# A change to a kernel

A Trainium2 kernel in Tile. Each change is traced through the code before it is run; then its result is given, and at the end why.

## The reference

~~~python
import numpy as np
def setup_inputs():
    batch, seq, heads, dim = (16, 512, 16, 64)
    return {'x': np.random.randn(batch, seq, heads, dim).astype(np.float32), 'cos': np.random.randn(seq, dim // 2).astype(np.float32), 'sin': np.random.randn(seq, dim // 2).astype(np.float32)}
def reference(x: np.ndarray, cos: np.ndarray, sin: np.ndarray) -> np.ndarray:
    batch, seq, heads, dim = x.shape
    half_dim = dim // 2
    x1, x2 = (x[..., :half_dim].copy(), x[..., half_dim:].copy())
    cos = cos[None, :, None, :].copy()
    sin = sin[None, :, None, :].copy()
    rotated_first = x1[..., :half_dim // 2] * cos[..., :half_dim // 2] - x1[..., half_dim // 2:] * sin[..., :half_dim // 2]
    rotated_second = x1[..., :half_dim // 2] * sin[..., :half_dim // 2] + x1[..., half_dim // 2:] * cos[..., :half_dim // 2]
    return np.concatenate([rotated_first, rotated_second, x2], axis=-1).astype(np.float32)
import numpy as _np_drawn
_drawn = setup_inputs
def setup_inputs():
    _np_drawn.random.seed(70126179)
    return _drawn()
~~~

## The kernel

This version passes the check below.

~~~python
from contextlib import ExitStack
import concourse.bass as bass
import concourse.tile as tile
from concourse import bass_utils, mybir
from concourse._compat import with_exitstack
@with_exitstack
def kernel_body(
    ctx: ExitStack,
    tc: tile.TileContext,
    x: bass.AP,
    cos: bass.AP,
    sin: bass.AP,
    out: bass.AP,
):
    nc = tc.nc
    fp32 = mybir.dt.float32
    P = 128
    B, S, H, D = x.shape
    Q = D // 4
    HF = D // 2
    K = 16
    T = B * S // (P * K)
    PB = S // K
    REP = P // PB
    R = H * D
    NS = 3
    KC = K // 2
    KM = 13
    xf = x.rearrange("b s h d -> (b s h d)").rearrange("(t p f) -> t p f", t=T, p=P)
    of = out.rearrange("b s h d -> (b s h d)").rearrange("(t p f) -> t p f", t=T, p=P)
    cosf = cos.rearrange("(p k) j -> p (k j)", k=K)
    sinf = sin.rearrange("(p k) j -> p (k j)", k=K)
    const_pool = ctx.enter_context(tc.tile_pool(name="const", bufs=1))
    b_pool = ctx.enter_context(tc.tile_pool(name="bp", bufs=1, space=bass.MemoryType.PSUM))
    ring = const_pool.tile([P, NS, K, H, D], fp32)
    stage = const_pool.tile([P, 2, K, HF], fp32)
    spun = const_pool.tile([P, 2 * K, Q], fp32)
    packed = const_pool.tile([PB, 2 * K, Q], fp32)
    table = const_pool.tile([P, 2, K, 2, Q], fp32)
    def rows(t, lo, hi):
        return ring[:, t % NS, lo:hi].rearrange("p k h d -> p (k h d)")
    def load(t, lo=0, hi=K):
        return nc.sync.dma_start(out=rows(t, lo, hi), in_=xf[t, :, lo * R : hi * R])
    def store(t, lo=0, hi=K, queue=nc.sync):
        return queue.dma_start(out=of[t, :, lo * R : hi * R], in_=rows(t, lo, hi))
    nc.vector.memset(stage[:, :, :, 0:Q], 0.0)
    spread = stage.rearrange("(j b) t k i -> j b t (k i)", b=REP)
    nc.gpsimd.dma_start(out=spread[:, 0, 0], in_=cosf)
    nc.gpsimd.dma_start(out=spread[:, 0, 1], in_=sinf)
    load(0)
    load(1)
    load(2, 0, KC)
    PQ = PB // REP
    nc.vector.stream_shuffle(
        out=spun[:],
        in_=stage.rearrange("p t k j -> p (t k) j")[:, :, 0:Q],
        mask=[j % PQ * REP for j in range(PB)],
    )
    for q in reversed(range(REP)):
        n = PQ * (q + 1)
        nc.vector.tensor_copy(out=packed[0:n], in_=spun[q * PB : q * PB + n])
    for r in range(REP):
        nc.vector.tensor_copy(
            out=table[r * PB : (r + 1) * PB].rearrange("p t k c j -> p (t k) c j"),
            in_=packed.unsqueeze(2).to_broadcast((PB, 2 * K, 2, Q)),
        )
    C = table[:, 0].rearrange("p k c j -> p k (c j)")
    Sn = table[:, 1].rearrange("p k c j -> p k (c j)")
    def rotate(t, lo, hi):
        x1 = ring[:, t % NS, lo:hi, :, 0:HF]
        c = C[:, lo:hi].unsqueeze(2).to_broadcast((P, hi - lo, H, HF))
        s = Sn[:, lo:hi].unsqueeze(2).to_broadcast((P, hi - lo, H, HF))
        b_full = b_pool.tile([P, KC, H, HF], fp32, name="b_t")
        b_t = b_full[:, 0 : hi - lo]
        nc.vector.tensor_mul(out=b_t, in0=x1, in1=s)
        nc.vector.tensor_mul(out=x1, in0=x1, in1=c)
        nc.vector.tensor_sub(
            out=x1[:, :, :, 0:Q], in0=x1[:, :, :, 0:Q], in1=b_t[:, :, :, Q:HF]
        )
        return nc.vector.tensor_add(
            out=x1[:, :, :, Q:HF], in0=x1[:, :, :, Q:HF], in1=b_t[:, :, :, 0:Q]
        )
    rotate(0, 0, KC)
    rotate(0, KC, K)
    store(0)
    load(2, KC, K)
    load(3)
    rotate(1, 0, KC)
    rotate(1, KC, K)
    behind_loads = store(1)
    rotate(2, 0, KC)
    near = rotate(2, KC, KM)
    rotate(2, KM, K)
    store(2, queue=nc.gpsimd)
    tc.add_manual_dep(
        behind_loads.ins,
        near.ins.name,
        mybir.DependencyInfo(mybir.DependencyClass.Sync, mybir.DependencyReason.DATA),
        reason="the store follows the loads at the DMA engines",
    )
    rotate(3, 0, KC)
    rotate(3, KC, K)
    store(3)
_INS = ['x', 'cos', 'sin']
_OUTS = [((16, 512, 16, 64), 'float32')]
def kernel(**inputs):
    import numpy as _np
    import concourse.bacc as _bacc
    import concourse.tile as _tile
    from concourse import mybir as _mybir
    from concourse.bass_utils import run_bass_kernel_spmd as _run
    nc = _bacc.Bacc("TRN2", target_bir_lowering=False, num_devices=1)
    arrays, args = {}, []
    for name in _INS:
        a = _np.ascontiguousarray(inputs[name])
        if a.dtype.kind in "iu":
            a = a.astype(_np.int64)
        arrays[f"in_{name}_dram"] = a
        args.append(nc.dram_tensor(f"in_{name}_dram", a.shape, _mybir.dt.from_np(a.dtype), kind="ExternalInput").ap())
    for i, (shape, dtype) in enumerate(_OUTS):
        dt = _mybir.dt.from_np(_np.dtype(dtype))
        args.append(nc.dram_tensor(f"out_{i}_dram", shape, dt, kind="ExternalOutput").ap())
    with _tile.TileContext(nc) as tc:
        kernel_body(tc, *args)
    r = _run(nc, [arrays], core_ids=[0])
    got = tuple(r.results[0][f"out_{i}_dram"] for i in range(len(_OUTS)))
    return got[0]
~~~

## The check

Each version is built for the chip and then run in the instruction-level simulator with its race detector on. The run must end, and the outputs must be finite and agree with the reference within bounds. A version can fail by a data race, a semaphore race, a deadlock, NaN or inf, wrong values, a read of memory that it has not written, or a refusal by the build. The simulator fills memory that was never written with NaN and refuses most reads of bytes that still belong to an earlier tile. Tile gives a tile its slot at its first write; tiles of one tag take their slots in the order in which the code first writes them, while other ready work may be reordered; a deadlock over slots is found when the kernel is built. The race detector takes semaphore waits and drains, with what follows from them, as order. Queue order serves between TensorE's matmuls and transposes, except in the row-tile case below; on another engine it does not order a compute instruction's write after an earlier compute instruction's read, whatever the distance. It also counts as data races, when nothing orders them, two engines on one PSUM bank and 32-partition quadrant, reads included; two matmuls from different row tiles of one tiling mode into one bank and quadrant; and two Pool instructions in which different Q7 cores both read or both write the same 16 partitions, the cores being counted from each operand's start partition. A wait on an engine's compute instruction covers its earlier compute instructions. Most reads of SBUF or PSUM bytes last written under another tensor's name are refused, padding included.

## Change 1, to the kernel above

~~~diff
--- before.py
+++ after.py
@@ -43,10 +43,9 @@
         return nc.sync.dma_start(out=rows(t, lo, hi), in_=xf[t, :, lo * R : hi * R])
     def store(t, lo=0, hi=K, queue=nc.sync):
         return queue.dma_start(out=of[t, :, lo * R : hi * R], in_=rows(t, lo, hi))
-    nc.vector.memset(stage[:, :, :, 0:Q], 0.0)
     spread = stage.rearrange("(j b) t k i -> j b t (k i)", b=REP)
-    nc.gpsimd.dma_start(out=spread[:, 0, 0], in_=cosf)
-    nc.gpsimd.dma_start(out=spread[:, 0, 1], in_=sinf)
+    nc.scalar.dma_start(out=spread[:, 0, 0], in_=cosf)
+    nc.scalar.dma_start(out=spread[:, 0, 1], in_=sinf)
     load(0)
     load(1)
     load(2, 0, KC)
~~~

### Trace

1. The diff has one hunk with two edits.
   - Removed: `nc.vector.memset(stage[:, :, :, 0:Q], 0.0)`, a VectorE write of the SBUF tile `stage`, columns 0..15 of each 32-wide group, on all 128 partitions.
   - Altered: the two loads of `cosf` and `sinf` into `spread[:, 0, 0]` and `spread[:, 0, 1]` move from the `nc.gpsimd` queue to `nc.scalar`. No shape, tag, pool or PSUM tile changes.

2. Constants: B=16, S=512, H=16, D=64, so Q=16, HF=32, K=16, T=4, PB=32, REP=4, PQ=8, KC=8. `stage` is [128, 2, 16, 32] fp32. `cosf` and `sinf` are [32, 512].

3. Is the new queue legal? The Trainium skill's DMA page ties casting and accumulation to the GpSimd queue, and allows plain copies from SP and ACT. Both sides here are fp32 and nothing accumulates. The SBUF side has dim 0 of 32 entries stepping four partitions, then 512 contiguous elements, and no later dim steps partitions. Each load is 32 runs of 2 KiB, far below the per-engine descriptor limit. The queue move closes as legal.

4. Is order lost by the move? `stage` now has two writers, DMAs to disjoint bytes: t=0 is the first 512 elements of a partition, t=1 the next 512. The only reader is `stream_shuffle`, which depends on both through the tile's tracked accesses, so semaphore waits are generated. The removed memset took with it the write-after-write wait of the DMAs on VectorE; no other access needed that wait. No race appears.

5. Which bytes of `stage` are written now? `spread = stage.rearrange("(j b) t k i -> j b t (k i)", b=REP)` maps partition p = 4j + b. Index b=0 leaves p = 0, 4, 8, ..., 64, ..., 124. First trip j=0 writes partition 0, middle j=16 writes partition 64, last j=31 writes partition 124. Partitions 1, 2, 3, 5, ..., 125, 126, 127 (96 of 128) get nothing from either load. Before the change the memset supplied columns 0:16 there.

6. Which bytes does the shuffle read? Its operand is `stage.rearrange("p t k j -> p (t k) j")[:, :, 0:Q]`, that is [128, 32, 16]: every partition, exactly the columns the memset covered. So on 96 partitions the operand names bytes that no instruction has written.

7. Do those bytes reach a result? The mask `[j % PQ * REP for j in range(PB)]` is 0, 4, ..., 28 repeated four times. Within each 32-partition group, output lane j takes input lane 4·(j mod 8). For group 0 the sources are 0..28; for group 2, 64..92; for group 3, 96..124. All are multiples of four, hence loaded. `spun` therefore holds only finite values on all 128 partitions.

8. Downstream values: the loop with q=3 copies `spun[96:128]` to `packed[0:32]`, q=2 copies 24 rows, q=1 copies 16, q=0 copies 8. The surviving rows 8q..8q+7 hold source partitions 32q + 4m, which carry table rows 8q + m. For q=2, m=3 this is partition 76, j=19, row 19. `table` and the rotations are as intended, so a wrong-value or NaN-output suspicion closes.

9. Does selection by the mask excuse the read itself? The instruction's input access pattern has 128 partitions and streams all of them; the mask is applied after the lanes are read. The Trainium skill's VectorE page lists the shuffle as a mode of a reshape unit ahead of the crossbar, which permutes 32 lanes already fetched. The check counts a read of memory that the kernel has not written as a failure, and the unselected lanes hold the simulator's NaN fill. Nothing else writes those partitions of `stage` before the shuffle, on any schedule. This stays open as a fault.

10. Remaining places: `load(0)`, `load(1)` and the half `load(2, 0, KC)` write `ring`, untouched by the edit. `store(2, queue=nc.gpsimd)` and the manual dependency from `near` to `behind_loads` are unchanged and involve no `stage` access. No deadlock follows from removing a writer.

11. Weighing: the queue move is sound and the numbers would come out right, because the mask picks only loaded lanes. The fault is the 96 partitions of `stage` that the shuffle's operand covers without a prior write, met on every schedule at the shuffle. The forecast is a refusal for reading never-written memory; the residual chance of a pass rests on only the selected lanes being counted as read.

Verdict before the run: it reads memory that it has not written, or goes out of bounds (chance of passing: 23 in 100).

### Result

The version read memory that it had not written, or went out of bounds.

~~~text
RuntimeError: Attempt to read data for sbuf tensor stage_62 (id: 7) accessed memory that's partially uninitialized
~~~

## Trying a fix

Step 9 found this fault. The message's `stage_62` (id 7) is the tile `stage`, and "partially uninitialized" fits the 96 of 128 partitions that lost their only writer with the removed `memset`. That line is the fault and must return; the move to `nc.scalar` stays.

~~~diff
--- before.py
+++ after.py
@@ -44,4 +44,5 @@
     def store(t, lo=0, hi=K, queue=nc.sync):
         return queue.dma_start(out=of[t, :, lo * R : hi * R], in_=rows(t, lo, hi))
+    nc.vector.memset(stage[:, :, :, 0:Q], 0.0)
     spread = stage.rearrange("(j b) t k i -> j b t (k i)", b=REP)
     nc.scalar.dma_start(out=spread[:, 0, 0], in_=cosf)
~~~

The memset covers columns 0:16 of every group on all 128 partitions, exactly what `stream_shuffle` reads, so no unwritten byte remains in its operand. The two loads on `nc.scalar` overlap the memset and must land after it; Tile tracks that write-after-write pair and makes the queue wait. No tile or space total changes. The remaining risk is a second fault from the new queue that the first one hid, which looks small. Chance of passing: 95 in 100.

The patched version passed the check.

The run confirms that filling columns 0:Q of `stage` removes the refusal, and that the two loads pass on `nc.scalar` with the memset ahead of them; the patched version was not run on a chip. The patch cures the fault, since every byte of the shuffle's operand now has a writer. It gives up the removal half of the change: the loads wait for VectorE again.

## Why change 1 failed

The deciding rule comes from the check and the message: every byte of the operand counts as read, whichever lanes the mask selects. Before the change the memset met it, filling every partition before the loads overwrote every fourth one. Since the mask takes only loaded lanes, the memset alters no result, and a chip would likely compute the same output without it (not run).

The trace in hindsight. Steps 5, 6 and 9 decided it. Recounted, the lane sources of step 7 and the example of step 8 (partition 76, j=19, row 19) hold. Step 9 went from the skill's pre-crossbar reshape unit to the claim that the mask applies after the lanes are read; that part was inference. The first result settles the doubt kept in step 11: the whole operand counts as read. The failing run's message said nothing of the queue move of step 3; the patched version keeps that move and passed.

To carry over. When a memset that looks redundant is removed, compare the bytes that the tile's remaining writers fill with all those the reader's access pattern names; a shuffle mask that discards the unwritten lanes does not exempt them from the simulator's read check.
